# A change to a kernel

A Trainium2 kernel in Tile. Each change is traced through the code before it is run; then its result is given, and at the end why.

## The inputs

From the reference program:

~~~python
D_MODEL = 1024
BATCH = 1
SEQ = 128
DEPTH = 1
DEC_BATCH = 1
DEC_SEQ = 512
PAST_LEN = 128
F32 = jnp.float32
GRID_W = 64
DA_HEADS = 4
DA_HEAD_DIM = 64
DA_WIDTH = DA_HEADS * 2 * DA_HEAD_DIM
ROPE_PAIRS_PER_AXIS = DA_HEAD_DIM // 4
ROPE_BASE = 10000.0
Q_BLOCK = 128
RW_HEADS = 8
RW_HEAD_DIM = 64
RW_WIDTH = RW_HEADS * RW_HEAD_DIM
DECAY_LORA = 64
AAA_LORA = 64
GATE_LORA = 128
RW_COLS = 3 * RW_WIDTH + DECAY_LORA + AAA_LORA + GATE_LORA
RW_LNX_EPS = 64e-5
N_IN = 3 * DA_WIDTH + RW_COLS + 2 * D_MODEL
D_FF = 2816
CONV_W = 3
LN_EPS = 1e-5
ALPHA = (2.0 * DEPTH) ** 0.25
BETA = (8.0 * DEPTH) ** -0.25
kernel_name = 'hybrid_diffattn_birwkv7_prefix_dit_step'
_drawn_inputs = setup_inputs
def setup_inputs(seed: int = 0) -> dict:
    key = jax.random.key(seed)
    ks = iter(jax.random.split(key, 48))
    def nrm(shape, scale):
        return scale * jax.random.normal(next(ks), shape, F32)
    L = DEPTH
    D = D_MODEL
    return {
        'x_prompt': nrm((BATCH, SEQ, D), 1.0),
        'x_sample': nrm((DEC_BATCH, DEC_SEQ, D), 1.0),
        'cache_k': nrm((DEC_BATCH, L, PAST_LEN, DA_HEADS, 2, DA_HEAD_DIM), 1.0),
        'cache_v': nrm((DEC_BATCH, L, PAST_LEN, DA_HEADS, 2 * DA_HEAD_DIM), 1.0),
        'state_rwkv': nrm((DEC_BATCH, L, 2, RW_HEADS, RW_HEAD_DIM, RW_HEAD_DIM), 0.1),
        'c': nrm((DEC_BATCH, D), 1.0),
        'c_ctx': nrm((D,), 1.0),
        'w_ada': nrm((L, D, 6 * D), D ** -0.5),
        'b_ada': nrm((L, 6 * D), 0.02),
        'w_in': nrm((L, D, N_IN), D ** -0.5),
        'rw_mu': jax.random.uniform(next(ks), (L, 2, RW_COLS), F32, 0.0, 0.5),
        'rw_w0': nrm((L, 2, RW_WIDTH), 0.5),
        'rw_w_up': nrm((L, 2, DECAY_LORA, RW_WIDTH), 0.5 * DECAY_LORA ** -0.5),
        'rw_a0': nrm((L, 2, RW_WIDTH), 0.3),
        'rw_a_up': nrm((L, 2, AAA_LORA, RW_WIDTH), AAA_LORA ** -0.5),
        'rw_g_up': nrm((L, GATE_LORA, RW_WIDTH), GATE_LORA ** -0.5),
        'rw_k_k': 0.85 + nrm((L, RW_WIDTH), 0.05),
        'rw_k_a': 1.0 + nrm((L, RW_WIDTH), 0.05),
        'rw_r_k': nrm((L, RW_HEADS, RW_HEAD_DIM), 0.1),
        'rw_lnx_g': 1.0 + nrm((L, RW_WIDTH), 0.05),
        'rw_lnx_b': nrm((L, RW_WIDTH), 0.02),
        'da_lambda': nrm((L, 4, DA_HEAD_DIM), 0.1),
        'da_subln_g': 1.0 + nrm((L, 2 * DA_HEAD_DIM), 0.05),
        'w_o_attn': nrm((L, DA_WIDTH, D), DA_WIDTH ** -0.5),
        'w_o_rwkv': nrm((L, RW_WIDTH, D), RW_WIDTH ** -0.5),
        'w_out': nrm((L, D, D), BETA * D ** -0.5),
        'ln1_g': 1.0 + nrm((L, D), 0.05),
        'ln1_b': nrm((L, D), 0.02),
        'w_up': nrm((L, D, 2 * D_FF), D ** -0.5),
        'conv_w': nrm((L, CONV_W, D_FF), CONV_W ** -0.5),
        'conv_b': nrm((L, D_FF), 0.02),
        'w_down': nrm((L, D_FF, D), BETA * D_FF ** -0.5),
        'ln2_g': 1.0 + nrm((L, D), 0.05),
        'ln2_b': nrm((L, D), 0.02),
    }
def setup_inputs(seed=0):
    import zlib
    import numpy as np
    out = dict(_drawn_inputs(seed))
    spreads = {}
    factors = {'state_rwkv': 8.0,
     'rw_lnx_g': 8.0,
     'rw_lnx_b': 48.707,
     'da_lambda': 2.856,
     'da_subln_g': 8.0,
     'ln1_b': 2.996,
     'conv_b': 8.0,
     'ln2_b': 2.844}
    for name, (base, spread) in spreads.items():
        noise = np.random.default_rng([zlib.crc32(name.encode()), seed]).standard_normal(out[name].shape)
        drawn = base * np.exp(spread * noise) if base else spread * noise
        out[name] = __import__('jax').numpy.asarray(drawn.astype(out[name].dtype))
    for name, factor in factors.items():
        out[name] = (out[name] * factor).astype(out[name].dtype)
    return out
~~~

## The kernel

This version passes the check below. Parts that the changes do not touch are left out, as marked.

~~~python
import math
from contextlib import ExitStack
import numpy as np
import concourse.bass as bass
import concourse.tile as tile
from concourse import mybir
from concourse.masks import make_identity
from concourse._compat import with_exitstack
F32 = mybir.dt.float32
F32R = mybir.dt.float32r
AF = mybir.ActivationFunctionType
ALU = mybir.AluOpType
# ... lines 13 to 15 left out
TP, TS, T = 128, 512, 640
D = 1024
KB = D // P
# ... lines 19 to 39 left out
KV = ()
ADB = 8
AD = (0, 0, 3, 6, 9, 12, 15, 18, 18)
EVA = (1,2,3)
EVZ = (1, 3)
TP_ = (2,)
TPZ = (2,)
LOP = (0,3)
LOZ = (2,3)
EH = math.exp(-0.5)
@with_exitstack
def tile_layer(ctx, tc, x_prompt, x_sample, cache_k, cache_v, state_rwkv, c, c_ctx, w_ada, b_ada, w_in,
# ... lines 52 to 59 stand in the diff
                              mybir.DependencyInfo(mybir.DependencyClass.NoSync, mybir.DependencyReason.DATA),
                              reason="psum group order")
        return bi
    const = ctx.enter_context(tc.tile_pool(name="const", bufs=1))
    wpool = ctx.enter_context(tc.tile_pool(name="wpool", bufs=2))
    psD = ctx.enter_context(tc.tile_pool(name="psD", bufs=2, space=PSUM))
    ident = const.tile([P, P], F32, name="ident")
    make_identity(nc, ident)
    mhalf = const.tile([P, 1], F32, name="mhalf")
    nc.gpsimd.memset(mhalf, -0.5)
    vecs0 = [("cc", c_ctx, 8), ("c", c, 8), ("bsh", b_ada[0:D], 8), ("bsc", b_ada[D:2 * D], 8)]
    vecs1 = [("mu0", rw_mu, 28), ("w0", rw_w0, 8), ("a0", rw_a0, 8), ("kk", rw_k_k, 4),
# ... lines 72 to 97 left out
    modT = const.tile([P, 48, 2], F32, name="modT")
    mod_dram = tc.dram_tile([2, 6 * D], F32, name="mod_dram")
    def ada_steps(c0, n, load, ps, small):
# ... lines 101 to 103 left out
        def step(kb):
# ... lines 105 to 108 left out
            for j in range(4):
                prev[0] = chain(prev[0], nc.tensor.matmul(ps[32 * j:32 * j + 32, 0:wd], s32[:, kb, :], wa[:, j * wd:(j + 1) * wd],
                                start=kb == 0, stop=kb == KB - 1))
        def finish():
# ... lines 113 to 123 left out
            nc.vector.tensor_copy(
                out=modT[:, c0 // P:(c0 + n) // P, :].rearrange("p (j jj) v -> p j jj v", j=4),
# ... lines 126 to 133 left out
    def mod(vec_i, kb, v):
        return modT[:, vec_i * 8 + kb, v:v + 1]
    SLAB = 4
    pin = tc.keep_in_program_order
    def load_w(src, kb, ncol=P, lo_eng=None, pin=lambda i: i):
        slabs = []
        for s0 in range(0, kb, SLAB):
# ... lines 141 to 147 left out
            slabs.append((s0, n, wh, wl))
        return slabs
    def dense(slabs, kb, xh, xl, evac):
# ... lines 151 to 164 left out
    def split(hi, lo, src, lo_eng=None):
        nc.scalar.copy(out=hi, in_=src)
        (lo_eng or nc.vector).tensor_tensor(out=lo, in0=src, in1=hi.bitcast(F32), op=ALU.subtract)
    mix = ExitStack()
    ctx.enter_context(mix)
    mixin = ExitStack()
    dv = const.tile([P, 14 + 8 + 8 + 4 + 4 + 4 + 1], F32, name="dv")
    cmu, hw0, ha0, hka, hka1 = dv[:, 0:14], dv[:, 14:22], dv[:, 22:30], dv[:, 30:34], dv[:, 34:38]
    sub8 = dv[:, 42:43]
    h_ctx = ExitStack()
    dg_dram = tc.dram_tile([4, 2, 80, 32, 32], F32, name="dg_dram")
    v_dram = tc.dram_tile([4, 5, P, P], F32, name="v_dram")
    yr_dram = tc.dram_tile([4, P, T], F32, name="yr_dram")
    hpool = h_ctx.enter_context(tc.tile_pool(name="hpool", bufs=1, side="right"))
# ... lines 179 to 184 stand in the diff
    with tc.tile_pool(name="start", bufs=1) as sp, tc.tile_pool(name="psS", bufs=2, space=PSUM) as psS:
        turn_vecs(*load_vecs(vecs0, 256, sp, nc.scalar))
        nc.vector.memset(s32, 0.0)
        cv = vec("cc", 0, 16)
        nc.scalar.activation(out=sil, in_=cv, func=AF.Tanh, scale=0.5)
        nc.vector.tensor_scalar(out=sil, in0=sil, scalar1=0.5, scalar2=0.5, op0=ALU.mult, op1=ALU.add)
        nc.vector.tensor_tensor(out=s32[:, :, 0:2], in0=sil.rearrange("p (v k) -> p k v", v=2),
                                in1=cv.rearrange("p (v k) -> p k v", v=2), op=ALU.mult)
        for q in range(4):
            cols = slice(256 * q, 256 * q + 256)
            wa = sp.tile([P, KB, 2, 256], F32, name="wa", tag="wa", bufs=3)
            for y in range(2):
# ... lines 197 to 210 left out
            for kb in range(KB):
                for j in range(4):
                    prev = chain(prev, nc.tensor.matmul(ps[32 * j:32 * j + 32, 0:P], s32[:, kb, :], wa[:, kb, j // 2, (j % 2) * P:(j % 2 + 1) * P],
# ... lines 214 to 218 left out
            nc.vector.tensor_tensor(out=modT[:, 2 * q:2 * q + 2, :], in0=mt[:, 0, :, 0:2],
                                    in1=vec("bsh", 2 * q, 2).unsqueeze(2).broadcast_to([P, 2, 2]), op=ALU.add)
            nc.vector.scalar_tensor_tensor(out=modT[:, 8 + 2 * q:10 + 2 * q, :], in0=mt[:, 1, :, 0:2], scalar=1.0,
                                           in1=vec("bsc", 2 * q, 2).unsqueeze(2).broadcast_to([P, 2, 2]), op0=ALU.add, op1=ALU.add)
            for k2 in range(2):
                kb = 2 * q + k2
                hf = sp.tile([P, T], F32, name="hf", tag="hf", bufs=2)
                for o, n, src, v in ((0, P, px[k2][:, 0:P], 0), (P, 3 * P, px[k2][:, P:4 * P], 1), (4 * P, P, ps[:, (2 + k2) * P:(3 + k2) * P], 1)):
                    nc.vector.tensor_scalar(out=hf[:, o:o + n], in0=src, scalar1=mod(1, kb, v), scalar2=mod(0, kb, v), op0=ALU.mult, op1=ALU.add)
                split(hh[:, kb, :], hl[:, kb, :], hf)
        vcol["mu1"] = vcol["mu0"] + 14
        turn_vecs(*v1)
        turn_vecs(*v2)
        nc.vector.tensor_tensor(out=cmu, in0=vec("mu0", 0, 14), in1=vec("mu1", 0, 14), op=ALU.add)
        nc.vector.tensor_scalar(out=cmu, in0=cmu, scalar1=-1.0, scalar2=1.0, op0=ALU.mult, op1=ALU.add)
        nc.vector.tensor_scalar(out=hw0, in0=vec("w0", 0, 8), scalar1=0.5, scalar2=None, op0=ALU.mult)
        nc.vector.tensor_scalar(out=ha0, in0=vec("a0", 0, 8), scalar1=0.5, scalar2=None, op0=ALU.mult)
# ... lines 236 to 241 stand in the diff
    bl = cb.tile([P, 2, P], F32, name="bl")
    nc.sync.dma_start(out=bl, in_=blocks.rearrange("d p n -> p d n"))
    bones, cmat = bl[:, 0, :], bl[:, 1, :]
    scm = cb.tile([P, NCH, 65], mybir.dt.bfloat16, name="scm")
    nc.gpsimd.memset(scm, 1.0)
    nc.gpsimd.memset(scm[:, :, 0:1], 0.0)
    raw = [cb.tile([P, 644], F32, name=f"raw{i}") for i in range(2)]
    for rt in raw:
        nc.gpsimd.memset(rt, 0.0)
    lw, xw, xa = (cb.tile([P, T], F32R, name=n_) for n_ in ("lw", "xw", "xa"))
    sg = cb.tile([P, T], F32, name="sg")
    nraw = [0]
    def token_shift(blk, out, pool, w=None):
# ... lines 255 to 263 left out
        dense(w, KB, hh, hl, evac)
# ... lines 265 to 273 left out
    def ft(name, w=T):
        return rp.tile([P, 650], F32, name=name, tag="f", bufs=FB)[:, 0:w]
    lwf = ft("lwf")
    token_shift(12, lwf, rp, w_first)
    nc.scalar.activation(out=lwf[0:64, :], in_=lwf[0:64, :], func=AF.Tanh)
    for x, o in ((xw, 0), (xa, 64)):
        here, there = slice(o, o + 64), slice(64 - o, 128 - o)
        nc.scalar.copy(out=x[here, :], in_=lwf[here, :])
        nc.vector.tensor_copy(out=x[there, :], in_=x[here, :])
        nc.vector.tensor_tensor(out=lw[here, :], in0=lwf[here, :], in1=x[here, :].bitcast(F32), op=ALU.subtract)
    token_shift(13, sg, rp)
    nc.scalar.activation(out=sg, in_=sg, func=AF.Tanh, scale=0.5)
# ... lines 286 to 291 stand in the diff
        nc.sync.dma_start(out=upw[64:128], in_=rw_a_up[:, :, cs].rearrange("d k n -> k d n"))
        ups_ = rp.tile([P, 2, 2, P], F32R, name="ups", tag="ups", bufs=UPB)
        for z, o in ((0, 0), (1, 64)):
            here, there = slice(o, o + 64), slice(64 - o, 128 - o)
            nc.scalar.copy(out=ups_[here, z], in_=upw[here])
            nc.gpsimd.tensor_tensor(out=ups_[there, z], in0=upw[here], in1=ups_[here, z].bitcast(F32), op=ALU.subtract)
        gup = rp.tile([P, P], F32, name="gup", tag="gup", bufs=2)
        nc.sync.dma_start(out=gup, in_=rw_g_up[:, cs])
        st_in = rp.tile([64, 2, 2, 64], F32, name="st_in", tag="st_in", bufs=2)
        for d in range(2):
            nc.sync.dma_start(out=st_in[:, d], in_=state_rwkv[d, 2 * i:2 * i + 2].rearrange("h v k -> v h k"))
        r, kr = (rp.tile([P, T], F32, name=n_, tag="rk", bufs=2) for n_ in ("r", "kr"))
# ... lines 304 to 312 left out
        rn = rp.tile([P, 5, 2], F32, name="rn", tag="rn", bufs=2)
        nc.vector.tensor_scalar(out=rn, in0=ps[:, 0:10].rearrange("p (b e) -> p b e", e=2), scalar1=floor, scalar2=None, op0=op)
        nc.gpsimd.tensor_tensor(out=rn, in0=rn, in1=mhalf.unsqueeze(2).broadcast_to([P, 5, 2]), op=ALU.pow)
        return rn
    def spread(rn):
        rx = ft("rx").rearrange("p (b m) -> p b m", m=P)
        (nc.scalar.copy if RXA else nc.vector.tensor_copy)(out=rx.rearrange("p b (e m) -> p b e m", e=2), in_=rn.unsqueeze(3).broadcast_to([P, 5, 2, CH]))
        for hf in range(2):
            ps = bank(psR, "m", 2)
            for t0, n, b, o in ((0, 128, 0, 0), (128, 128, 1, 0), (256, 64, 2, 0), (0, 64, 2, 64), (64, 128, 3, 0), (192, 128, 4, 0))[3 * hf:3 * hf + 3]:
                nc.tensor.matmul(ps[:, t0:t0 + n], rx[:, b, :], ident[:, o:o + n], start=True, stop=True)
# ... lines 324 to 335 stand in the diff
        nc.gpsimd.memset(gs, 0.0)
        kfs = []
        r3, kk3 = (t.rearrange("p (c s) -> p c s", s=CH) for t in (r, kk))
        for d in range(2):
            ld = rp.tile([P, NCH, 65], F32, name="ld", tag="f", bufs=FB)
            ta = ft("ta")
            for hf in range(2):
                sl = slice(hf * HALF, (hf + 1) * HALF)
                ps = bank(psR, "m", 2)
                nc.tensor.matmul(ps[:, 0:HALF], upw[:, 0, d, :], xw[:, sl], start=True, stop=False)
                nc.tensor.matmul(ps[:, 0:HALF], upw[0:64, 0, d, :], lw[0:64, sl], start=False, stop=True)
# ... lines 347 to 377 left out
            inv = Ec[:, :, inc]
            nc.scalar.activation(out=inv, in_=inv, func=AF.Exp, scale=-sgn)
            rev = slice(None, None, 1 if d == 0 else -1)
            nc.gpsimd.tensor_tensor(out=AR[d][:, :, 0, rev], in0=kk3, in1=big[:, :, exc], op=ALU.mult)
            nc.gpsimd.tensor_tensor(out=AR[d][:, :, 1, :], in0=r3, in1=big[:, :, inc], op=ALU.mult)
            nb = BK[d][:, :, 0, rev]
            nc.vector.scalar_tensor_tensor(out=nb, in0=ta.rearrange("p (c s) -> p c s", s=CH), scalar=1.0, in1=kk3, op0=ALU.add, op1=ALU.mult)
            nc.vector.scalar_tensor_tensor(out=nb, in0=nb, scalar=-0.5, in1=inv, op0=ALU.mult, op1=ALU.mult)
            nc.vector.tensor_scalar(out=ta, in0=ta, scalar1=hka[:, i:i + 1], scalar2=hka1[:, i:i + 1], op0=ALU.mult, op1=ALU.add)
            kf = ta
            nc.gpsimd.tensor_tensor(out=kf, in0=kr, in1=ta, op=ALU.mult)
# ... lines 389 to 394 stand in the diff
        vrev = ft("vrev")
        nc.scalar.copy(out=vrev.rearrange("p (c s) -> p c s", s=CH), in_=v.rearrange("p (c s) -> p c s", s=CH)[:, :, ::-1])
# ... lines 397 to 402 stand in the diff
            ps = bank(psR, "m", 2)
            for q in range(4):
                d, cc = (j0 + q) // NCH, (j0 + q) % NCH
                nc.tensor.matmul(ps[:, q * P:(q + 1) * P], BK[d][64 * e:64 * e + 64, cc, :, :], AR[d][64 * e:64 * e + 64, cc, :, :],
                                 start=True, stop=True)
            d0, d1 = j0 // NCH, (j0 + 3) // NCH
            q0 = e * 20 + j0
            if d0 == d1:
                nc.vector.tensor_tensor(out=MS[:, q0:q0 + 4, :], in0=ps.rearrange("p (c s) -> p c s", s=P),
                                        in1=mk[:, d0:d0 + 1, :].broadcast_to([P, 4, P]), op=ALU.mult)
            else:
                nc.vector.tensor_tensor(out=MS[:, q0:q0 + 4, :].rearrange("p (d c) s -> p d c s", d=2),
                                        in0=ps.rearrange("p (d c s) -> p d c s", d=2, s=P),
                                        in1=mk.unsqueeze(2).broadcast_to([P, 2, 2, P]), op=ALU.mult)
# ... lines 417 to 422 stand in the diff
                ps = bank(psR, "m", 2)
                for q in range(n):
                    nc.tensor.transpose(out=ps[:, q * P:(q + 1) * P], in_=src[:, (p0 + q) * P:(p0 + q + 1) * P], identity=ident)
                for par in range(2):
                    (nc.scalar.copy if par else nc.vector.tensor_copy)(
                        out=UV[64:128, :, d, 2 * p0 + par:2 * (p0 + n):2, :].rearrange("p e c s -> p c e s"),
                        in_=ps[64 * par:64 * par + 64, 0:n * P].rearrange("p (c e s) -> p c e s", e=2, s=CH))
        BT = rp.tile([P, 2 * NCH, P], F32, name="BT", tag="bt")
        for g in range(5):
            ps = bank(psR, "m", 2)
            for q in range(4):
                dc = g * 4 + q
                nc.tensor.transpose(out=ps[:, q * P:(q + 1) * P], in_=BK[dc // NCH][:, dc % NCH, :, :], identity=ident)
            (nc.scalar.copy if g % 2 else nc.vector.tensor_copy)(out=BT[:, g * 4:g * 4 + 4, :], in_=ps.rearrange("p (c s) -> p c s", s=P))
# ... lines 437 to 442 stand in the diff
            nc.sync.dma_start(out=dg_dram[i, 0, 40 * b:40 * b + 40].rearrange("q s t -> s q t"), in_=MS[32 * b:32 * b + 32, :, 32 * b:32 * b + 32])
        nc.sync.dma_start(out=X.rearrange("p s t -> p (s t)"), in_=dg_dram[i, 0].rearrange("q s t -> q (s t)"))
        nc.vector.memset(X.rearrange("p s t -> p (s t)")[:, ::33], 1.0)
        for j in range(1, 31):
            tv = tmp[:, 0:j * (31 - j)].rearrange("p (r t) -> p r t", t=31 - j)
            nc.vector.tensor_tensor(out=tv, in0=X[:, 0:j, j:j + 1].broadcast_to([80, j, 31 - j]),
                                    in1=X[:, j:j + 1, j + 1:32].broadcast_to([80, j, 31 - j]), op=ALU.mult)
            nc.vector.tensor_tensor(out=X[:, 0:j, j + 1:32], in0=X[:, 0:j, j + 1:32], in1=tv, op=ALU.add)
        nc.sync.dma_start(out=dg_dram[i, 1].rearrange("q s t -> q (s t)"), in_=X.rearrange("p s t -> p (s t)"))
        for b in range(2):
# ... lines 453 to 458 stand in the diff
        ps = bank(psR, "m", 2)
        for ix in range(40):
            g, sl = ix % 4, ix // 4
            nc.tensor.matmul(ps[32 * g:32 * g + 32, sl * 32:sl * 32 + 32], MS[0:32, ix, 32:64], Y11[:, ix, :], start=True, stop=True)
        for g in range(4):
            (nc.scalar.copy if g % 2 else nc.vector.tensor_copy)(
                out=Vt[32:64, g::4, :], in_=ps[32 * g:32 * g + 32, 0:320].rearrange("p (c s) -> p c s", s=32))
        ps = bank(psR, "m", 2)
        for ix in range(40):
            g, sl = ix % 4, ix // 4
            nc.tensor.matmul(ps[32 * g:32 * g + 32, sl * 32:sl * 32 + 32], Vt[32:64, ix, :], MS[32:64, ix, 32:64], start=True, stop=True)
# ... lines 470 to 475 stand in the diff
            nc.tensor.transpose(out=ps[:, d * 64:d * 64 + 64], in_=st_in[:, d, :, :], identity=ident[0:64, 0:64])
            nc.vector.tensor_scalar(out=ST[:, d, 2 if d == 0 else 9, :], in0=ps[:, d * 64:d * 64 + 64],
                                    scalar1=gs[:, d, 10:11], scalar2=None, op0=ALU.mult)
        FS = rp.tile([P, 2, CH], F32, name="FS", tag="fs")
        UVf = UV.rearrange("p e d c s -> p e (d c) s")
        for g in range(3):
            n = 8 if g < 2 else 4
            ps = bank(psR, "m", 2)
            for q in range(n):
                for e in range(2):
                    nc.tensor.matmul(ps[64 * e:64 * e + 64, q * 64:q * 64 + 64], MS[64:128, e * 20 + g * 8 + q, 0:64],
                                     UVf[64:128, e, g * 8 + q, :], start=True, stop=True)
# ... lines 488 to 493 stand in the diff
            if state:
                for k, (d, cc) in enumerate(ins):
                    for e in range(2):
                        nc.tensor.matmul(r1[64 * e:64 * e + 64, k * 64:k * 64 + 64], AR[d][64 * e:64 * e + 64, cc, 0, :],
                                         ST[64 * e:64 * e + 64, d, cc, :], start=True, stop=True)
                R1 = rp.tile([64, 2, 2, CH], F32, name="R1", tag="r1", bufs=2)
                for e in range(2):
                    nc.vector.tensor_tensor(out=R1[:, e], in0=UVf[0:64, e, rs, :], op=ALU.add,
                                            in1=r1[64 * e:64 * e + 64, :].rearrange("p (k s) -> p k s", s=CH))
            for k, (d, cc) in enumerate(ins):
                for e in range(2):
# ... lines 505 to 525 left out
                    nc.vector.scalar_tensor_tensor(out=dst, in0=src, scalar=g, in1=S0g, op0=ALU.mult, op1=ALU.add)
        for s in range(8):
            step([(0, 2 + s), (1, 9 - s)], slice(2 + s, 20 - s, 17 - 2 * s), True, None if s == 7 else False)
            if s < 2:
                step([(0, s), (1, 1 - s)], slice(s, 12 - s, 11 - 2 * s), s == 1, s == 1)
        ps = bank(psR, "m", 2)
        fo = rp.tile([64, 2, P], F32, name="fo", tag="tmpx")
        for d in range(2):
            nc.tensor.transpose(out=ps[0:64, d * P:(d + 1) * P], in_=FS[:, d, :], identity=ident)
        nc.scalar.copy(out=fo, in_=ps[0:64, 0:256].rearrange("p (d k) -> p d k", d=2))
        for d in range(2):
            nc.sync.dma_start(out=new_s[d, 2 * i:2 * i + 2].rearrange("e v k -> v e k"), in_=fo[:, d, :].rearrange("p (e k) -> p e k", e=2))
# ... lines 538 to 543 stand in the diff
            for e in range(2):
                prev = None
                for cc in range(c0, c0 + n):
                    o = ps[64 * e:64 * e + 64, (cc - c0) * 64:(cc - c0) * 64 + 64]
                    mm = []
                    for d in range(2):
                        mm.append((UV[:, e, d, cc, :], MS[:, e * 20 + d * NCH + cc, 64:128]))
                        if not ((d == 0 and cc == 0) or (d == 1 and cc == 1)):
                            mm.append((ST[64 * e:64 * e + 64, d, cc, :], AR[d][64 * e:64 * e + 64, cc, 1, :]))
# ... lines 553 to 561 stand in the diff
            ps = bank(psR, "m", 2)
            nc.tensor.matmul(ps[:, 0:HALF], cmat, y[:, sl], start=True, stop=True)
            nc.vector.tensor_copy(out=yc[:, sl], in_=ps[:, 0:HALF])
            nc.scalar.activation(out=sd[:, sl], in_=ps[:, 0:HALF], func=AF.Square, scale=0.125)
        rn = rsqrt_heads(sd, ALU.add, LNX_EPS)
        for hf, ps in enumerate(spread(rn)):
            sl = slice(hf * HALF, (hf + 1) * HALF)
            nc.vector.tensor_tensor(out=yc[:, sl], in0=yc[:, sl], in1=ps[:, 0:HALF], op=ALU.mult)
        for hf in range(2):
            sl = slice(hf * HALF, (hf + 1) * HALF)
            ps = bank(psR, "m", 2)
            nc.tensor.matmul(ps[:, 0:HALF], bones, bon[:, sl], start=True, stop=True)
            nc.vector.tensor_tensor(out=v[:, sl], in0=ps[:, 0:HALF], in1=v[:, sl], op=ALU.mult)
        nc.vector.scalar_tensor_tensor(out=yc, in0=yc, scalar=vec("lxg", i), in1=v, op0=ALU.mult, op1=ALU.add)
        for hf in range(2):
            sl = slice(hf * HALF, (hf + 1) * HALF)
            ps = bank(psR, "m", 2)
# ... lines 579 to 584 stand in the diff
    PQ = nc.sync
    fl = fctx.enter_context(tc.tile_pool(name="fill", bufs=1, side="right"))
    rope = fl.tile([P, 2, 72], F32, name="rope")
    nc.sync.dma_start(out=rope, in_=rope_t.rearrange("a p n -> p a n"))
    def turn(eng, x, a):
# ... lines 590 to 595 stand in the diff
            nc.scalar.copy(out=vt[:, hf * HALF:(hf + 1) * HALF], in_=pd)
        dense(load_w(w_in[:, 1024 + n4 * P:1024 + (n4 + 1) * P], KB), KB, hh, hl, evac)
        vs = fl.tile([P, 5, P], F32, name="vs", tag="o", bufs=OB)
        for z0, nz in ((0, 4), (4, 1)):
            ps = psD.tile([P, 512], F32, name="ps_d")
            for z in range(nz):
                nc.tensor.transpose(out=ps[:, z * P:(z + 1) * P], in_=vt[:, (z0 + z) * P:(z0 + z + 1) * P], identity=ident)
            nc.vector.tensor_copy(out=vs[:, z0:z0 + nz, :], in_=ps[:, 0:nz * P].rearrange("p (b n) -> p b n", n=P))
        AQ.dma_start(out=v_dram[n4].rearrange("b p n -> p b n"), in_=vs)
        AQ.dma_start(out=new_v[:, n4 * P:(n4 + 1) * P], in_=vs[:, 0, :])
    def qk(h, col, out, scale, keyoff):
        w = load_w(w_in[:, col:col + P], KB)
        def evac(hf, pd):
            nc.scalar.activation(out=out[:, hf * HALF:(hf + 1) * HALF], in_=pd, func=AF.Copy, scale=scale)
        dense(w, KB, hh, hl, evac)
# ... lines 611 to 616 left out
    def qk_head(h):
        def ot(name, dt=F32):
            return fl.tile([P, T], dt, name=name, tag="o", bufs=OB)
        for z, (col, scale) in enumerate(((h * P, 0.125), (512 + h * P, 1.0))):
# ... lines 621 to 623 left out
            if z == 1:
# ... lines 625 to 630 left out
                AQ.dma_start(out=new_k[:, h * P:(h + 1) * P], in_=ck[:, 2 * P:3 * P])
                co = ck.bitcast(F32R)
                split(co[:, 3 * P:4 * P], co[:, 4 * P:5 * P], ck[:, P:2 * P], nc.gpsimd)
# ... lines 634 to 636 left out
            split(hi, t_.bitcast(F32R), t_, nc.gpsimd)
            AQ.dma_start(out=dst[0, :, 0:T], in_=hi.bitcast(F32))
            PQ.dma_start(out=dst[1, :, 0:T], in_=t_)
    g_dram = tc.dram_tile([2, KB, P, T], F32, name="g_dram")
    qk_dram = tc.dram_tile([2, 4, 2, P, T + P], F32, name="qk_dram")
    def gate(br, n):
        tg = fl.tile([P, T], F32, name="tg", tag="o", bufs=OB)
        col = 3328 + br * D + n * P
        def ev_g(hf, pd):
            nc.scalar.activation(out=tg[:, hf * HALF:(hf + 1) * HALF], in_=pd, func=AF.Tanh, scale=0.5)
        dense(load_w(w_in[:, col:col + P], KB), KB, hh, hl, ev_g)
        AQ.dma_start(out=g_dram[br, n], in_=tg)
    HP = 4000
    def hp(*fs):
        with tc.high_priority(offset=HP):
# ... lines 652 to 659 stand in the diff
    def pair(i):
        hp(lambda: rw_b(i), lambda: rw_e(i - 1), lambda: rw_c(i), lambda: rw_d(i), lambda: rw_i(i), lambda: rw_f(i - 1), lambda: rw_m(i))
    rw_a(0)
    rw_b(0)
    rw_c(0)
    rw_d(0)
    rw_i(0)
    rw_m(0)
    F = FILLS
    fill(F[0])
    rw_a(1)
    pair(1)
    fill(F[1])
    rw_a(2)
    fill(F[2])
    pair(2)
    fill(F[3])
    rw_a(3)
    fill(F[4])
    pair(3)
    fill(30)
    fctx.close()
    h_ctx.close()
# ... lines 683 to 688 stand in the diff
    def abank(tag):
        return psA.tile([P, 512], F32, name=tag, tag=tag)
    lq = ap_.tile([1, 4, 64], F32, name="lq")
    nc.scalar.dma_start(out=lq, in_=da_lambda.rearrange("(o a) k -> o a k", o=1))
    lp = ap_.tile([1, 2, 64], F32, name="lp")
    nc.vector.tensor_tensor(out=lp, in0=lq[:, 0::2, :], in1=lq[:, 1::2, :], op=ALU.mult)
    ls = ap_.tile([1, 2], F32, name="ls")
    nc.vector.tensor_reduce(out=ls, in_=lp, axis=AX.X, op=ALU.add)
    nc.scalar.activation(out=ls, in_=ls, func=AF.Exp)
    l1 = ap_.tile([1, 1], F32, name="l1")
    nc.vector.tensor_tensor(out=l1, in0=ls[:, 1:2], in1=ls[:, 0:1], op=ALU.subtract)
    nc.vector.tensor_scalar(out=l1, in0=l1, scalar1=-LAM_INIT, scalar2=None, op0=ALU.add)
    ones1 = ap_.tile([1, P], F32, name="ones1")
    nc.vector.memset(ones1, 1.0)
    ps = abank("T")
    nc.tensor.matmul(ps[:, 0:1], ones1, l1, start=True, stop=True)
# ... lines 705 to 710 stand in the diff
        qs, kh, kl = [], [], []
        for m in range(2):
            rows = slice(64 * m, 64 * m + 64)
            for lst, nm, w, z, ys, nb in ((qs, "qs", T, 0, (0, 1), 3), (kh, "ks", T + P, 1, (0, 0), 6), (kl, "ks", T + P, 1, (1, 1), 6)):
                t_ = ap_.tile([P, w], F32R, name=nm, tag=nm, bufs=nb)
                for y in range(2):
                    nc.sync.dma_start(out=t_[64 * y:64 * y + 64, :].bitcast(F32), in_=qk_dram[z, h, ys[y], rows, 0:w])
                lst.append(t_)
        oh = ap_.tile([P, 5, P], F32, name="oh", tag="oh", bufs=1)
        ss = ap_.tile([P, 5], F32, name="ss", tag="ss", bufs=1)
        for t5 in range(5):
            k0, nk_ = (0, 1) if t5 == 0 else (P, 5)
# ... lines 723 to 725 left out
            for m in range(2):
# ... lines 727 to 735 left out
                pz.append(pt)
# ... lines 737 to 760 left out
        nc.vector.tensor_tensor(out=oh, in0=oh, in1=ss.unsqueeze(2).broadcast_to([P, 5, P]), op=ALU.mult)
        Tp = psA.tile([P, 2, 512], F32, name="S", tag="S", bufs=2)
        Tf = Tp.rearrange("p z n -> p (z n)")
        for t5 in range(5):
            nc.tensor.transpose(out=Tf[:, t5 * P:(t5 + 1) * P], in_=oh[:, t5, :], identity=ident)
        nc.scalar.activation(out=mos[0][:, h, :], in_=Tf[:, 0:T], func=AF.Copy, scale=sub8)
        nc.vector.scalar_tensor_tensor(out=mos[1][:, h, :], in0=Tf[:, 0:T], scalar=sub8, in1=mos[0][:, h, :].bitcast(F32),
                                       op0=ALU.mult, op1=ALU.subtract)
    wctx = ExitStack()
    mosp = wctx.enter_context(tc.tile_pool(name="mosp", bufs=1, reuse_waits="tile"))
    wap_ctx = ExitStack()
    wap = wap_ctx.enter_context(tc.tile_pool(name="wap", bufs=1, reuse_waits="tile"))
# ... lines 773 to 778 stand in the diff
        adas += ada_steps(D * g, D, load, None, small)
    def load_split(pool, nm, src):
        th, tl = (pool.tile([P, 4, T], F32R, name=nm + x, bufs=1) for x in "hl")
        for q in range(4):
            tf = pool.tile([P, T], F32, name="tf", tag="tf", bufs=2)
            nc.sync.dma_start(out=tf, in_=src[q])
            split(th[:, q, :], tl[:, q, :], tf, nc.gpsimd)
        return th, tl
    def project(pool, br, xs, wo, n):
        tg = pool.tile([P, T], F32, name="tg", tag="tg", bufs=3)
        nc.sync.dma_start(out=tg, in_=g_dram[br, n])
        def ev_o(hf, pd):
            sl = slice(hf * HALF, (hf + 1) * HALF)
            nc.vector.scalar_tensor_tensor(out=tg[:, sl], in0=tg[:, sl], scalar=1.0, in1=pd, op0=ALU.add, op1=ALU.mult)
        dense(load_w(wo[:, n * P:(n + 1) * P], 4), 4, xs[0], xs[1], ev_o)
# ... lines 794 to 805 stand in the diff
    mpool_ctx = ExitStack()
    mpool = mpool_ctx.enter_context(tc.tile_pool(name="mpool", bufs=1, side="right", reuse_waits="tile"))
    mh = mpool.tile([P, KB, T], F32R, name="mh")
    ml = mpool.tile([P, KB, T], F32R, name="ml")
    with tc.tile_pool(name="yp", bufs=2, reuse_waits="tile") as yp:
        for n in range(KB):
            ma = yp.tile([P, T], F32, name="ma", tag="ma", bufs=3)
            nc.sync.dma_start(out=ma, in_=g_dram[1, n])
            tg = project(yp, 0, mos, w_o_attn, n)
            nc.vector.tensor_tensor(out=ma, in0=ma, in1=tg, op=ALU.add)
# ... lines 816 to 821 stand in the diff
    for v in range(2):
        nc.vector.scalar_tensor_tensor(out=sc2[:, 0, :, v], in0=modT[:, 32:40, v], scalar=1.0, in1=vec("l1g", 0, 8), op0=ALU.add, op1=ALU.mult)
        nc.vector.scalar_tensor_tensor(out=sc2[:, 1, :, v], in0=modT[:, 32:40, v], scalar=1.0, in1=vec("l1b", 0, 8), op0=ALU.add, op1=ALU.mult)
        nc.vector.tensor_tensor(out=sc2[:, 1, :, v], in0=sc2[:, 1, :, v], in1=modT[:, 24:32, v], op=ALU.add)
    def norm_stats(z, pool):
        st = pool.tile([P, 2, 6], F32, name="bst", tag="bst", bufs=2)
        for b in range(2):
            nc.vector.bn_stats(out=st[:, b, :], in_=z[:, b * 512:(b + 1) * 512])
        return norm_rest(st, pool)
    def norm_rest(st, pool):
        mv = pool.tile([P, 2], F32, name="bmv", tag="bmv", bufs=2)
        nc.vector.bn_aggr(out=mv, in_=st)
# ... lines 834 to 839 left out
    def mix_products(ps, t5, wo, k):
        a_h, a_l = mh[:, k, t5 * P:(t5 + 1) * P], ml[:, k, t5 * P:(t5 + 1) * P]
# ... lines 842 to 845 left out
    def load_up(j, pool):
# ... lines 847 to 852 left out
        for q in range(4):
# ... lines 854 to 856 left out
            ups.append(ws)
    with tc.tile_pool(name="p_out", bufs=1, reuse_waits="tile") as po:
# ... lines 859 to 862 left out
        def residual(ps, t5, zs, gb1):
            tmp = po.tile([P, 512], F32, name="gm", tag="gm", bufs=2)
            zt = zacc[:, t5, zs]
# ... lines 866 to 879 left out
        for k in range(KB):
# ... lines 881 to 884 left out
            if k > 2:
                pin(nc.sync.dma_start(out=zacc[:, k - 3, :], in_=x_prompt if k == 3 else x_sample[(k - 4) * P:(k - 3) * P, :]))
# ... lines 887 to 896 left out
        for k in range(KB):
# ... lines 898 to 900 left out
            split(hi, lo, ws, nc.gpsimd)
            wo.append((hi, lo))
        accs = five_banks()
        for t5 in range(5):
# ... lines 905 to 908 left out
            z1 = zacc[:, t5, :]
# ... lines 910 to 921 left out
                    else:
                        nc.vector.tensor_scalar(out=hf[:, k0 + k, :], in0=pt[:, k * P:(k + 1) * P], scalar1=sc2[:, 0, k0 + k, v:v + 1],
                                                scalar2=sc2[:, 1, k0 + k, v:v + 1], op0=ALU.mult, op1=ALU.add)
            b12, b21, b22 = (hf[:, 4 * k:4 * k + 4, 64 * h:64 * h + 64] for k, h in ((0, 1), (1, 0), (1, 1)))
            t1, t2, t4 = (tt[:, q] for q in range(3))
            for q, (o, x0, x1) in enumerate(((t1, b12, hf[:, 0:4, 0:64]), (t2, b22, t1), (b12, b22, b12), (t4, t2, b21))):
                (nc.gpsimd if q in (TP_ if t5 < 4 else TPZ) else nc.vector).tensor_tensor(out=o, in0=x0, in1=x1, op=ALU.subtract)
            cols = slice(64 * t5, 64 * t5 + 64)
            for i, (q, n, src) in enumerate(((0, 2, hf.rearrange("p (y k) n -> p y k n", y=2)[:, :, :, 0:64]), (2, 1, b22.unsqueeze(1)),
                                             (3, 2, tt[:, 0:2]), (5, 1, b12.unsqueeze(1)), (6, 1, t4.unsqueeze(1)))):
                split(oph[:, q:q + n, :, cols], opl[:, q:q + n, :, cols], src, nc.gpsimd if i in (LOP if t5 < 4 else LOZ) else None)
# ... lines 933 to 938 stand in the diff
        ln_ctx = ExitStack()
        lnp = ln_ctx.enter_context(tc.tile_pool(name="lnp", bufs=1, reuse_waits="tile"))
        more, lnb = [], [None]
        def carry(i):
            if i % 5 == 0:
                lnb[0] = lnp.tile([P, D], F32, name="lnb", tag="lnb")
                nc.scalar.dma_start(out=lnb[0], in_=(ln1_b if i else ln1_g).partition_broadcast(P))
                nc.scalar.activation(out=lnb[0], in_=lnb[0], func=AF.Copy, scale=ALPHA)
            z1 = zacc[:, i % 5, :]
            tc.keep_in_program_order(nc.vector.tensor_tensor(out=z1, in0=z1, in1=lnb[0], op=ALU.add if i > 4 else ALU.mult))
        def row(name):
# ... lines 950 to 953 left out
        def up_weights(j):
# ... lines 955 to 962 left out
            for q, a in enumerate((a11, s2, a12, s1, s4, s3, a22)):
                wh, wl = ((more[0] if more and q in XQ else wpool).tile([P, 4, P], F32R, name=n_, tag=n_, bufs=XB if more and q in XQ else 3) for n_ in ("wh", "wl"))
                split(wh, wl, a, nc.vector if q in ULO else nc.gpsimd)
                ops.append((wh, wl))
            return ops
        def ffn_block(j):
# ... lines 969 to 1008 left out
            split(gh, gl, ge, nc.gpsimd if GLP else None)
# ... lines 1010 to 1015 left out
        def down(j, first, last, g, col, accs):
# ... lines 1017 to 1019 left out
            split(wh, wl, ws)
            for t5 in range(5):
                down_one(accs[t5], t5, g, wh, wl, first, last)
        def flush(acc, t5, col, eng):
            f = row("fz")[:, 0:512]
            nc.vector.tensor_tensor(out=f, in0=acc, in1=gb2[:, 0 if t5 == 0 else 1, col:col + 512], op=ALU.mult)
            eng.tensor_tensor(out=zacc[:, t5, col:col + 512], in0=zacc[:, t5, col:col + 512], in1=f, op=ALU.add)
        def finish(t5, acc, st):
            z = zacc[:, t5, :]
# ... lines 1029 to 1033 left out
            for y in range(2):
# ... lines 1035 to 1041 left out
                nc.sync.dma_start(out=y_prompt[:, zs] if t5 == 0 else y_sample[(t5 - 1) * P:t5 * P, zs], in_=z[:, zs])
# ... lines 1043 to 1046 left out
        def block(j):
# ... lines 1048 to 1050 left out
            if j == 9:
                ln_ctx.close()
                more.append(ln_ctx.enter_context(tc.tile_pool(name="xp", bufs=1, reuse_waits="tile")))
        block(0)
        for j0, n in zip(starts, groups):
# ... lines 1056 to 1058 left out
            for j in js[1:]:
                block(j)
                pending.append(j)
# ... lines 1062 to 1084 left out
            for t5 in range(5):
                st = ep.tile([P, 2, 6], F32, name=f"st{t5}", bufs=1)
                nc.vector.bn_stats(out=st[:, 0, :], in_=zacc[:, t5, 0:512])
                sts.append(st)
# ... lines 1089 to 1091 left out
            for j, g in list(zip(js, gs_))[n - TJ:]:
# ... lines 1093 to 1095 left out
                split(wh, wl, ws)
                ends.append((g, wh, wl))
# ... lines 1098 to 1102 left out
def _constants():
# ... lines 1104 to 1106 left out
    inv = np.float32(10000.0) ** (-np.arange(16, dtype=np.float32) / np.float32(16))
    ang = np.concatenate([row[:, None] * inv, col[:, None] * inv], -1).astype(np.float32)
# ... lines 1109 to 1130 left out
def kernel(**inputs):
# ... lines 1132 to 1137 left out
    for name, a in given.items():
        arrays[f"in_{name}_dram"] = a
        args.append(nc.dram_tensor(f"in_{name}_dram", a.shape, mybir.dt.from_np(a.dtype), kind="ExternalInput").ap())
    for i, (shape, _) in enumerate(_OUTS):
        args.append(nc.dram_tensor(f"out_{i}_dram", shape, F32, kind="ExternalOutput").ap())
# ... lines 1143 to 1146 left out
~~~

## The check

Each version is built for the chip and then run in the instruction-level simulator with its race detector on. The run must end, and the outputs must be finite and agree with the reference within bounds. A version can fail by a data race, a semaphore race, a deadlock, NaN or inf, wrong values, a read of memory that it has not written, or a refusal by the build. The simulator fills memory that was never written with NaN and refuses most reads of bytes that still belong to an earlier tile. Tile gives a tile its slot at its first write; tiles of one tag take their slots in the order in which the code first writes them, while other ready work may be reordered; a deadlock over slots is found when the kernel is built. The race detector takes semaphore waits and drains, with what follows from them, as order. Queue order serves between TensorE's matmuls and transposes, except in the row-tile case below; on another engine it does not order a compute instruction's write after an earlier compute instruction's read, whatever the distance. It also counts as data races, when nothing orders them, two engines on one PSUM bank and 32-partition quadrant, reads included; two matmuls from different row tiles of one tiling mode into one bank and quadrant; and two Pool instructions in which different Q7 cores both read or both write the same 16 partitions, the cores being counted from each operand's start partition. A wait on an engine's compute instruction covers its earlier compute instructions. Most reads of SBUF or PSUM bytes last written under another tensor's name are refused, padding included.

## Change 1, to the kernel above

~~~diff
--- before.py
+++ after.py
@@ -52,8 +52,15 @@
                rw_mu, rw_w0, rw_w_up, rw_a0, rw_a_up, rw_g_up, rw_k_k, rw_k_a, rw_r_k, rw_lnx_g, rw_lnx_b,
                da_lambda, da_subln_g, w_o_attn, w_o_rwkv, w_out, ln1_g, ln1_b, w_up, conv_w, conv_b,
                w_down, ln2_g, ln2_b, rope_t, masks, blocks,
-               y_prompt, y_sample, new_k, new_v, new_s):
+               y_prompt, y_sample, new_k, new_v, new_s, dbg=None):
     nc = tc.nc
+    dbg = dbg or {}
+    def dump(name, ap):
+        if name in dbg:
+            nc.sync.dma_start(out=dbg[name], in_=ap)
+    def mark(name):
+        if "mark" in dbg:
+            dbg["mark"].append((int(nc.cur_bb.bb.instructions[-1].name.split("-")[1]), name))
     def chain(prev, bi):
         if prev is not None:
             tc.add_manual_dep(bi.ins, prev.ins.name,
@@ -179,6 +186,7 @@
     hh = hpool.tile([P, KB, T], F32R, name="hh")
     hl = hpool.tile([P, KB, T], F32R, name="hl")
     W_RW = 1536
+    mark("start")
     psR = mixin.enter_context(tc.tile_pool(name="psR", bufs=1, space=PSUM))
     def bank(pool, tag, bufs=1):
         return pool.tile([P, 512], F32, name="ps_" + tag, tag=tag, bufs=bufs)
@@ -236,6 +244,8 @@
         nc.vector.tensor_scalar(out=hka, in0=vec("ka", 0, 4), scalar1=0.5, scalar2=None, op0=ALU.mult)
         nc.vector.tensor_scalar(out=hka1, in0=vec("ka", 0, 4), scalar1=-0.5, scalar2=1.0, op0=ALU.mult, op1=ALU.add)
         nc.vector.tensor_scalar(out=sub8, in0=vec("sub"), scalar1=1.0 - LAM_INIT, scalar2=None, op0=ALU.mult)
+    dump("modT", modT)
+    dump("hh", hh.bitcast(F32))
     cb = mixin.enter_context(tc.tile_pool(name="cb", bufs=1))
     mk = cb.tile([P, 2, P], F32, name="mk")
     nc.sync.dma_start(out=mk, in_=masks.rearrange("d p n -> p d n"))
@@ -286,6 +296,7 @@
     nc.vector.tensor_scalar(out=sg, in0=sg, scalar1=0.5, scalar2=0.5, op0=ALU.mult, op1=ALU.add)
     R = [dict() for _ in range(4)]
     def rw_a(i):
+        mark("rw:dense")
         cs = slice(i * P, (i + 1) * P)
         upw = rp.tile([P, 2, P], F32, name="upw", tag="upw", bufs=1)
         nc.sync.dma_start(out=upw[0:64], in_=rw_w_up[:, :, cs].rearrange("d k n -> k d n"))
@@ -324,12 +335,14 @@
             yield ps
     def rw_b(i):
         r, kr, v, upw = (R[i][k] for k in ("r", "kr", "v", "upw"))
+        mark("rw:kk")
         kk = ft("kk")
         nc.scalar.activation(out=kk, in_=kr, func=AF.Square, scale=vec("kk", i))
         rn = rsqrt_heads(kk, ALU.max, 1e-24)
         for hf, ps in enumerate(spread(rn)):
             sl = slice(hf * HALF, (hf + 1) * HALF)
             nc.vector.scalar_tensor_tensor(out=kk[:, sl], in0=kr[:, sl], scalar=vec("kk", i), in1=ps[:, 0:HALF], op0=ALU.mult, op1=ALU.mult)
+        mark("rw:prep")
         AR = [rp.tile([P, NCH, 2, CH], F32, name=f"AR{d}", tag=f"ar{d}", bufs=2) for d in range(2)]
         BK = [rp.tile([P, NCH, 2, CH], F32, name=f"BK{d}", tag="bk", bufs=2) for d in range(2)]
         gs = rp.tile([P, 2, 12], F32, name="gs", tag="gs", bufs=2)
@@ -389,6 +402,7 @@
             kfs.append(kf)
             nc.vector.tensor_tensor(out=BK[d][:, :, 1, rev], in0=kf.rearrange("p (c s) -> p c s", s=CH), in1=inv, op=ALU.mult)
         nc.scalar.activation(out=gs, in_=gs, func=AF.Exp)
+        mark("rw:bon")
         bon = kfs[0]
         nc.gpsimd.tensor_tensor(out=bon, in0=kfs[0], in1=kfs[1], op=ALU.add)
         nc.vector.scalar_tensor_tensor(out=bon, in0=bon, scalar=vec("rk", i), in1=r, op0=ALU.mult, op1=ALU.mult)
@@ -397,6 +411,7 @@
         R[i].update(AR=AR, BK=BK, gs=gs, bon=bon, vrev=vrev)
     def rw_c(i):
         AR, BK, v, vrev = (R[i][k] for k in ("AR", "BK", "v", "vrev"))
+        mark("rw:a")
         MS = rp.tile([P, 4 * NCH, P], F32, name="MS", tag="ms")
         for g in range(NCH):
             e, j0 = g % 2, (g // 2) * 4
@@ -417,6 +432,7 @@
         R[i].update(MS=MS)
     def rw_d(i):
         BK, v, vrev = (R[i][k] for k in ("BK", "v", "vrev"))
+        mark("rw:tok")
         UV = rp.tile([P, 2, 2, NCH, CH], F32, name="UV", tag="uv")
         for d, src in ((0, v), (1, vrev)):
             for p0, n in ((0, 4), (4, 1)):
@@ -437,6 +453,7 @@
         R[i].update(UV=UV, BT=BT)
     def rw_i(i):
         MS = R[i]["MS"]
+        mark("rw:inv")
         X = rp.tile([80, 32, 32], F32, name="X", tag="bk", bufs=2)
         tmp = rp.tile([80, 256], F32, name="tmpx", tag="tmpx")
         for b in range(2):
@@ -453,6 +470,7 @@
             nc.sync.dma_start(out=MS[32 * b:32 * b + 32, :, 32 * b:32 * b + 32], in_=dg_dram[i, 1, 40 * b:40 * b + 40].rearrange("q s t -> s q t"))
     def rw_m(i):
         AR, BT, UV, gs, st_in, MS = (R[i][k] for k in ("AR", "BT", "UV", "gs", "st_in", "MS"))
+        mark("rw:merge")
         Y11 = rp.tile([32, 40, 32], F32, name="Y11", tag="bk", bufs=2)
         nc.vector.transpose(out=Y11, in_=MS[0:32, :, 0:32])
         Vt = rp.tile([64, 40, 32], F32, name="Vt", tag="bk", bufs=2)
@@ -470,6 +488,7 @@
         for g in range(4):
             (nc.scalar.copy if g % 2 else nc.vector.tensor_copy)(
                 out=MS[0:32, g::4, 32:64], in_=ps[32 * g:32 * g + 32, 0:320].rearrange("p (c s) -> p c s", s=32))
+        mark("rw:chain0")
         ST = rp.tile([P, 2, NCH, CH], F32, name="ST", tag="st")
         ps = bank(psR, "m", 2)
         for d in range(2):
@@ -488,6 +507,7 @@
             for e in range(2):
                 (nc.scalar.copy if e else nc.vector.tensor_copy)(
                     out=UVf[0:64, e, g * 8:g * 8 + n, :], in_=ps[64 * e:64 * e + 64, 0:n * 64].rearrange("p (k s) -> p k s", s=CH))
+        mark("rw:chain")
         def step(ins, rs, state, last):
             ps = bank(psR, "ch", 2)
             r1, pu, pst = (ps[:, 128 * q:128 * q + 128] for q in range(3))
@@ -538,6 +558,7 @@
         R[i].update(UV=UV, ST=ST)
     def rw_e(i):
         AR, MS, UV, ST = (R[i][k] for k in ("AR", "MS", "UV", "ST"))
+        mark("rw:y")
         y = ft("y")
         for c0, n in ((0, 2), (2, 8)):
             ps = bank(psR, "m", 2)
@@ -553,9 +574,12 @@
                     for z, (a, b) in enumerate(mm):
                         prev = chain(prev, nc.tensor.matmul(o, a, b, start=z == 0, stop=z == len(mm) - 1))
             nc.scalar.copy(out=y[:, c0 * 64:(c0 + n) * 64], in_=ps[:, 0:n * 64])
+        if i == 0:
+            dump("y0", y)
         R[i].update(y=y)
     def rw_f(i):
         v, bon, gup, y = (R[i][k] for k in ("v", "bon", "gup", "y"))
+        mark("rw:ln")
         yc, sd = ft("yc"), ft("sd")
         for hf in range(2):
             sl = slice(hf * HALF, (hf + 1) * HALF)
@@ -579,6 +603,7 @@
             nc.tensor.matmul(ps[:, 0:HALF], gup, sg[:, sl], start=True, stop=True)
             nc.vector.scalar_tensor_tensor(out=yc[:, sl], in0=yc[:, sl], scalar=vec("lxb", i), in1=ps[:, 0:HALF], op0=ALU.add, op1=ALU.mult)
         nc.sync.dma_start(out=yr_dram[i], in_=yc)
+    mark("att")
     fctx = ExitStack()
     OB = 4
     AQ = nc.scalar
@@ -590,6 +615,7 @@
         x3 = x.rearrange("p (y x) -> p y x", x=64)
         eng.tensor_tensor(out=x3, in0=x3, in1=rope[:, a, 0:8].unsqueeze(2).broadcast_to([P, 8, 64]), op=ALU.mult)
         eng.tensor_tensor(out=x3, in0=x3, in1=rope[:, a, 8:72].unsqueeze(1).broadcast_to([P, 8, 64]), op=ALU.mult)
+    mark("fill")
     def values(n4):
         vt = fl.tile([P, T], F32, name="vt", tag="o", bufs=OB)
         def evac(hf, pd):
@@ -652,8 +678,9 @@
             for f in fs:
                 f()
     fills = [lambda z=z: values(z) for z in range(4)] + [lambda z=z: qk_head(z) for z in range(4)] + \
-        [lambda z=z: gate(z // 8, z % 8) for z in range(16)]
+        [lambda z=z: gate(z // 8, z % 8) for z in range(8)]
     def fill(n):
+        mark("fill")
         for f in fills[:n]:
             f()
         del fills[:n]
@@ -683,6 +710,7 @@
     hp(lambda: rw_e(3), lambda: rw_f(3))
     rwctx.close()
     mixin.close()
+    mark("att")
     actx = ExitStack()
     ap_ = actx.enter_context(tc.tile_pool(name="att", bufs=1, side="right", reuse_waits="tile"))
     psA = actx.enter_context(tc.tile_pool(name="psA", bufs=1, space=PSUM, reuse_waits="tile"))
@@ -705,6 +733,7 @@
     nlam = ap_.tile([P, 1], F32, name="nlam")
     nc.vector.tensor_copy(out=nlam, in_=ps[:, 0:1])
     def attend(h):
+        mark("att:h")
         V = ap_.tile([P, 6, P], F32, name="V", tag="V", bufs=2)
         nc.sync.dma_start(out=V[:, 0:5, :], in_=v_dram[h].rearrange("b p n -> p b n"))
         nc.sync.dma_start(out=V[:, 5, :], in_=cache_v[:, h * P:(h + 1) * P])
@@ -773,6 +802,7 @@
     mos = [mosp.tile([P, 4, T], F32R, name=f"mo{x}") for x in "hl"]
     for h in range(4):
         attend(h)
+    mark("ada2")
     load, small = ada_pool(wap, 1024, 8)
     adas = []
     for g in (2, 3, 4):
@@ -794,12 +824,15 @@
         return tg
     yrs = load_split(wap, "yr", yr_dram)
     for n in range(KB):
+        mark("wr")
         tg = project(wap, 1, yrs, w_o_rwkv, n)
         nc.sync.dma_start(out=g_dram[1, n], in_=tg)
+        mark("ada2")
         for f in adas[27 * n // 8:27 * (n + 1) // 8]:
             f()
     actx.close()
     wap_ctx.close()
+    mark("comb")
     op_ctx = ctx.enter_context(ExitStack())
     opool = op_ctx.enter_context(tc.tile_pool(name="opool", bufs=1, side="right", reuse_waits="tile"))
     oph, opl = (opool.tile([P, 7, 4, HALF], F32R, name=f"op{x}") for x in "hl")
@@ -816,6 +849,8 @@
             split(mh[:, n, :], ml[:, n, :], ma, nc.gpsimd)
     wctx.close()
     mix.close()
+    dump("mh", mh.bitcast(F32))
+    mark("wout")
     tail = ctx.enter_context(tc.tile_pool(name="tail", bufs=1, reuse_waits="tile"))
     zacc = tail.tile([P, 5, D], F32, name="zacc")
     sc2 = tail.tile([P, 2, KB, 2], F32, name="sc2")
@@ -933,6 +968,8 @@
         load_up(0, None)
         ada_ctx.close()
     mpool_ctx.close()
+    dump("zacc", zacc)
+    mark("mlp")
     with tc.tile_pool(name="mlp", bufs=2, reuse_waits="tile") as mp:
         gb2 = mp.tile([P, 2, D], F32, name="gb2", bufs=1)
         nc.scalar.dma_start(out=gb2, in_=mod_dram[:, 5 * D:6 * D].partition_broadcast(P))
~~~

### Trace

1. The hunks in order.
- The signature gains `dbg=None`, and `dump` and `mark` are defined.
- `mark("start")` is added before the pool `psR`.
- `dump("modT", modT)` and `dump("hh", hh.bitcast(F32))` are added after the start pools close.
- `mark(...)` is added at the head of `rw_a`, `rw_c`, `rw_d`, `rw_i`, `rw_e` and `rw_f`, and at two or three places each in `rw_b` and `rw_m`.
- `dump("y0", y)` is added in `rw_e` for `i == 0`.
- `mark` is added before `fctx`, before `values`, and inside `fill`.
- The list `fills` has its gate part cut from `range(16)` to `range(8)`, which touches `g_dram`, tag `o` of pool `fl`, tiles of `psD` and the AQ queue.
- `mark` is added around attention, `ada2`, `wr`, `comb`, `wout` and `mlp`.
- `dump("mh", ...)` and `dump("zacc", zacc)` are added near the end.

2. Do the dumps or marks emit anything? `dbg = dbg or {}` gives an empty dict when no argument arrives. `if name in dbg` is then false for `modT`, `hh`, `y0`, `mh` and `zacc`, and `"mark" in dbg` is false too. No instruction is added. The call inside `kernel` is in omitted lines, but that part is not in the diff, and it passed to a signature without `dbg`, so the default holds.

3. Can the evaluated arguments fail in Python? `hh.bitcast(F32)` and `mh.bitcast(F32)` are formed even with an empty dict. The kernel already calls `bitcast` on a whole tile with `ck.bitcast(F32R)`, and both types have 4 bytes. `hh` and `hl` belong to `hpool`, which closes only at `h_ctx.close()`. `mh` belongs to `mpool`, still open at its dump. `y`, `modT` and `zacc` are bound names at their dumps. An access pattern that is built and dropped makes no access. Nothing is left of this question.

4. Are the closures defined before use? `mark` and `dump` sit at the top of the body, ahead of `rw_a`, `fill`, `attend` and the rest. No printed line rebinds them.

5. Now the list `fills`. Before, it held 4 `values`, 4 `qk_head` and 16 gates, 24 entries. The gates were `gate(z // 8, z % 8)`:
- z = 0 gives gate(0, 0).
- z = 7 gives gate(0, 7).
- z = 8 gives gate(1, 0).
- z = 15 gives gate(1, 7).

After, the list has 16 entries, and its last gate is z = 7, gate(0, 7). For every z in 0..7, `z // 8` is 0, so no entry has `br` = 1.

6. Does the drain of the list tolerate the shorter length? `for f in fills[:n]` and `del fills[:n]` both accept an n beyond the length. The values in `FILLS` are in omitted lines, but `fill(30)` runs whatever remains, and 30 exceeds 16. All four `values`, all four `qk_head` and gates (0, 0..7) are issued. There are fewer users of tag `o` and of `psD`, with no new waits, so no slot cycle can come from this. The removed entries also removed their own loads of `w_in` at columns 3328 + 1024 + n * 128 and their stores. No other printed step reads what those stores wrote except through `g_dram`.

7. Who writes `g_dram`, and who reads it? The tile is `g_dram = tc.dram_tile([2, KB, P, T], ...)`, with index 0 the branch. The printed writers are:
- `AQ.dma_start(out=g_dram[br, n], in_=tg)` in `gate`, now only for br = 0.
- `nc.sync.dma_start(out=g_dram[1, n], in_=tg)` in the rwkv projection loop, after `project`.

The printed readers are:
- `nc.sync.dma_start(out=tg, in_=g_dram[br, n])` in `project`.
- `nc.sync.dma_start(out=ma, in_=g_dram[1, n])` in the combine loop.

8. Is the branch-1 plane written by something else before the projection reads it? Trace the loop `for n in range(KB)` after `load_split(wap, "yr", yr_dram)`:
- n = 0: `project(wap, 1, yrs, w_o_rwkv, 0)` reads `g_dram[1, 0]`, 128 x 640 fp32 values. The only printed store to those bytes is the one on the next line, issued after this read and made from its result.
- n = 4: it reads `g_dram[1, 4]`; earlier trips stored planes 0 to 3 only.
- n = 7: it reads `g_dram[1, 7]`; earlier trips stored 0 to 6.

Every trip therefore reads its plane before any write to it. The old writer was gate(1, n). The omitted lines hold no visible call to `gate`, and the lines around `fills` are printed in the diff with no second list for branch 1.

9. Could the missing gate be harmless in the arithmetic? `project` computes `(tg + 1.0) * pd`, with tg meant to be tanh of half the gate input. With the memory at its NaN fill, the product is NaN. It is stored to `g_dram[1, n]`, read as `ma`, added to the branch-0 product and split into `mh` and `ml`, which feed the output projection. No select or mask discards it, so the value matters everywhere downstream.

10. Would the build stop first? `g_dram` as a tile has a first write, by gate(0, 0) in a fill, so it has a dependency record. Shapes and operand rules for the read are unchanged. The build has no printed reason to refuse. The Trainium skill does not say anything about unwritten DRAM.

11. Branch 0: `project(yp, 0, mos, w_o_attn, n)` reads `g_dram[0, n]`, written by gates z = 0..7, so this half stays sound. `v_dram` and `qk_dram` still get all four heads from `values` and `qk_head`.

12. Weighing. The marks and dumps are inert. The cut to `range(8)` removes the only earlier writer of the `g_dram[1, ...]` plane, which `project` with br = 1 reads on all eight trips. This holds on every schedule, since no writer exists to be ordered ahead. No race or deadlock arises ahead of it. The first event met is the DMA at n = 0 reading never-written DRAM; NaN is the consequence of that read. The forecast is a failure by a read of memory never written, with NaN as the nearest alternative label.

Verdict before the run: it reads memory that it has not written, or goes out of bounds (chance of passing: 3 in 100).

### Result

The version produced NaN or inf.

~~~text
NonfiniteError: g_dram_586 has 81920 nan elements, 100%
~~~

## Trying a fix

Steps 5, 7 and 8 found this fault. The 81920 NaN elements of `g_dram_586` are one 128 x 640 plane, `g_dram[1, n]`, read in `project`. The cut to `range(8)` set it off; the repair must supply `gate(1, n)` for all eight n.

~~~diff
--- before.py
+++ after.py
@@ -679,5 +679,5 @@
                 f()
     fills = [lambda z=z: values(z) for z in range(4)] + [lambda z=z: qk_head(z) for z in range(4)] + \
-        [lambda z=z: gate(z // 8, z % 8) for z in range(8)]
+        [lambda z=z: gate(z // 8, z % 8) for z in range(16)]
     def fill(n):
         mark("fill")
~~~

With `range(16)`, z = 8 to 15 again store the eight planes of branch 1, and `fill(30)` drains all 24 entries before the projection reads them. The list, its tag `o` tiles and its `psD` use return to those of the passing version. The dumps and marks stay and emit nothing with an empty `dbg`. The remaining risk is a Python error in an added argument such as `mh.bitcast(F32)`, which the failing run gave no sign of. Chance of passing: 97 in 100.

The patched version passed the check.

The run confirms that storing the branch 1 gates before `project` reads them is enough; the patched version was not run on a chip. It cures the fault and adds no order to that of the passing version. It gives up one part of the change, the shorter gate list; what is left of the change is the marks and dumps alone, and those are what this run tested. "`fill(30)` drains all 24 entries" is inexact: it takes what the earlier `fill` calls left, and `FILLS` is left out.

## Why change 1 failed

The deciding rule comes from the check's statement: memory never written holds NaN. A store computed from a read cannot supply that read. Before the change, gates (1, 0) to (1, 7) wrote each plane first. By the code a chip would be harmed too (not run): the gate would be whatever HBM held, multiplied into the RWKV branch and passed on to the output projection.

The trace in hindsight. Steps 5, 7 and 8 hold and decided it. Step 12 put the unwritten read first and NaN as its consequence; the verdict took the former as its label, while the simulator reported NaN in `g_dram`, the alternative that step 12 named. Step 2 rested on the omitted call inside `kernel`, and steps 6 and 8 on printed lines only, since `FILLS` and other code are left out. The failing run settles the doubt in step 8 about a hidden writer of branch 1, and that in step 10 about an earlier build refusal: neither occurred. The pass of the patched version, which keeps the marks and dumps, bears out step 3 on the added arguments.

To carry over. When a change shortens a list of deferred work, expand its index arithmetic over the old and the new range and match each dropped entry's store to later reads of the same bytes. A store that comes after such a read does not replace the dropped one.
